# A change to a kernel

A Trainium2 kernel in raw Bass. Each change is traced through the code before it is run; then its result is given, and at the end why.

## The inputs

From the reference program:

~~~python
D_MODEL = 2048
BATCH = 1
SEQ = 256
DEPTH = 2
DEC_BATCH = 8
DEC_SEQ = 1
PAST_LEN = 2048
PAGE_SIZE = 128
N_EVEN = (DEPTH + 1) // 2
N_ODD = DEPTH // 2
HEAD_DIM = 128
H_A = D_MODEL // (2 * HEAD_DIM)
DK_A = HEAD_DIM
DV_A = HEAD_DIM
H_B = D_MODEL // (2 * HEAD_DIM)
DH_B = HEAD_DIM
MOBA_BLOCK = 256
MOBA_TOPK = 3
MOBA_QCHUNK = 16
ROT_DIM = DH_B // 4
ROPE_THETA = 500000.0
H_C = 8
DK_C = D_MODEL // H_C
DV_C = D_MODEL // H_C
RET_THETA = 10000.0
SCAN_CHUNK = 64
D_FF = 256 * ((8 * D_MODEL // 3 + 255) // 256)
CONV_W = 3
EPS = 1e-6
A_W = H_A * DK_A
B_W = H_B * DH_B
EVEN_IN = 4 * A_W + 3 * B_W
ODD_IN = 2 * H_C * DK_C + 2 * H_C * DV_C
PAGES_PER_BLOCK = MOBA_BLOCK // PAGE_SIZE
kernel_name = 'hgrn2_moba_retention_convffn_step'
_drawn_inputs = setup_inputs
def setup_inputs(seed: int = 0) -> dict:
    key = jax.random.key(seed)
    ks = jax.random.split(key, 24)
    f32 = jnp.float32
    n_pages = PAST_LEN // PAGE_SIZE
    used = DEC_BATCH * n_pages
    n_pool = used + max(1, used // 4)
    def nrm(k, shape, s):
        return jax.random.normal(k, shape, f32) * s
    perm = jax.random.permutation(ks[0], n_pool)
    page_table = perm[:used].reshape(DEC_BATCH, n_pages).astype(jnp.int32)
    return {
        'x_prompt': nrm(ks[1], (BATCH, SEQ, D_MODEL), 1.0),
        'x_sample': nrm(ks[2], (DEC_BATCH, DEC_SEQ, D_MODEL), 1.0),
        'cache_k': nrm(ks[3], (N_EVEN, n_pool, PAGE_SIZE, H_B, DH_B), 1.0),
        'cache_v': nrm(ks[4], (N_EVEN, n_pool, PAGE_SIZE, H_B, DH_B), 1.0),
        'page_table': page_table,
        'state_hgrn': nrm(ks[5], (N_EVEN, DEC_BATCH, H_A, DK_A, DV_A), 0.5),
        'state_ret': nrm(ks[6], (N_ODD, DEC_BATCH, H_C, DK_C, DV_C), 1.0),
        'state_conv': nrm(ks[7], (DEPTH, DEC_BATCH, CONV_W - 1, D_FF), 1.0),
        'norm_mix': 1.0 + nrm(ks[8], (DEPTH, D_MODEL), 0.05),
        'norm_ffn': 1.0 + nrm(ks[9], (DEPTH, D_MODEL), 0.05),
        'norm_final': 1.0 + nrm(ks[10], (D_MODEL,), 0.05),
        'w_in_even': nrm(ks[11], (N_EVEN, D_MODEL, EVEN_IN), D_MODEL ** -0.5),
        'w_out_even': nrm(ks[12], (N_EVEN, A_W + B_W, D_MODEL), (A_W + B_W) ** -0.5),
        'gn_hgrn': 1.0 + nrm(ks[13], (N_EVEN, A_W), 0.05),
        'lb_hgrn': nrm(ks[14], (N_EVEN, A_W), 0.5),
        'w_in_odd': nrm(ks[15], (N_ODD, D_MODEL, ODD_IN), D_MODEL ** -0.5),
        'w_out_odd': nrm(ks[16], (N_ODD, H_C * DV_C, D_MODEL), (H_C * DV_C) ** -0.5),
        'gn_ret': 1.0 + nrm(ks[17], (N_ODD, H_C * DV_C), 0.05),
        'w_ffn_in': nrm(ks[18], (DEPTH, D_MODEL, 2 * D_FF), D_MODEL ** -0.5),
        'conv_w': nrm(ks[19], (DEPTH, CONV_W, D_FF), CONV_W ** -0.5),
        'conv_b': nrm(ks[20], (DEPTH, D_FF), 0.01),
        'w_ffn_out': nrm(ks[21], (DEPTH, D_FF, D_MODEL), D_FF ** -0.5),
    }
def setup_inputs(seed=0):
    import zlib
    import numpy as np
    out = dict(_drawn_inputs(seed))
    spreads = {}
    factors = {'conv_b': 7.269}
    for name, (base, spread) in spreads.items():
        noise = np.random.default_rng([zlib.crc32(name.encode()), seed]).standard_normal(out[name].shape)
        drawn = base * np.exp(spread * noise) if base else spread * noise
        out[name] = jnp.asarray(drawn.astype(out[name].dtype))
    for name, factor in factors.items():
        out[name] = (out[name] * factor).astype(out[name].dtype)
    return out
~~~

## The kernel

This version passes the check below. Parts that the changes do not touch are left out, as marked.

~~~python
from contextlib import ExitStack
import numpy as np
import concourse.bass as bass
from concourse import mybir
F32 = mybir.dt.float32
F32R = mybir.dt.float32r
I32 = mybir.dt.int32
ALU = mybir.AluOpType
ACT = mybir.ActivationFunctionType
AX_X = mybir.AxisListType.X
P = 128
SEQ, DEC = 256, 8
TOK = SEQ + DEC
D_MODEL, D_FF = 2048, 5632
MT = D_MODEL // P
FT = D_FF // P
HEADS = 8
# ... lines 18 to 21 left out
CHUNK = 64
NCH = SEQ // CHUNK
LEVELS = 6
EPS = 1e-6
RK = 256
SLOTS = 8
UNIT = 4 * P
# ... lines 29 to 34 left out
V_GNH = 5 * MT
V_GNR = V_GNH + HEADS
# ... lines 37 to 39 left out
ZE = 7 * HEADS
Z_Q, Z_K, Z_V, Z_G = (2 * HEADS * n for n in range(4))
ZO = 8 * HEADS
class Steps:
    def __init__(self, sem, names):
        self.sem, self.names, self.K = sem, list(names), len(names)
        self.index = {n: k + 1 for k, n in enumerate(self.names)}
        assert len(self.index) == self.K
        self.next = 0
    def one(self, name):
        assert self.names[self.next % self.K] == name, (self.names[self.next % self.K], name)
        self.next += 1
        return 1
    def at(self, name, turn=0):
        return turn * self.K + self.index[name]
    def before(self, turn):
        return turn * self.K
class Phase:
    def __init__(self, kind, weights, first, tiles, ktu, src, t0):
        self.kind, self.w, self.first, self.n, self.ktu, self.src, self.t0 = kind, weights, first, tiles, ktu, src, t0
        self.u0 = 4 * t0
    def end(self):
        return self.t0 + self.n
def hybrid_step(nc, x_in, vecs, conv_state, w_even_in, w_even_out, w_odd_in, w_odd_out, w_f0_in, w_f0_o0, w_f0_o1,
# ... lines 64 to 67 left out
    with ctx:
        def sb(name, shape, dt=F32, stack=ctx):
            return stack.enter_context(nc.sbuf_tensor(name, shape, dt))
        def sem(name):
            return ctx.enter_context(nc.semaphore(name))
        raw = sb("raw", [P, SLOTS, UNIT])
        whi = sb("whi", [P, SLOTS, UNIT], F32R)
        wlo = sb("wlo", [P, SLOTS, UNIT], F32R)
        x = sb("x", [P, MT, TOK])
        hA = (sb("hA_hi", [P, MT, TOK], F32R), sb("hA_lo", [P, MT, TOK], F32R))
        vec = sb("vec", [P, V_ALL])
        rstd = sb("rstd", [P, TOK])
# ... lines 80 to 86 stand in the diff
            def se(name, shape, dt=F32):
                return sb(name, shape, dt, part)
            ze = se("ze", [P, ZE, TOK])
# ... lines 90 to 106 left out
            vs = se("vs", [P, HEADS, DEC])
# ... lines 108 to 124 left out
            with ExitStack() as sub:
# ... lines 126 to 129 left out
                t1 = sh("t1", [P, TOK])
                t2 = sh("t2", [P, TOK])
                lsg = sh("lsg", [P, TOK])
                ka = sh("ka", [P, TOK])
# ... lines 134 to 142 left out
                kv8 = sh("kv8", [8, 2 * P])
                qm = sh("qm", [P, 8, 8])
                so8 = sh("so8", [8, P])
# ... lines 146 to 152 left out
        with ExitStack() as part:
# ... lines 154 to 159 left out
            Sst = sq_("Sst", [P, NCH, P])
            S0 = sq_("S0", [P, DEC, P])
            vm8 = sq_("vm8", [8, 8, P])
            oT = sq_("oT", [P, TOK])
        with ExitStack() as part:
# ... lines 165 to 168 left out
            dmat = so("dmat", [P, 384])
# ... lines 170 to 173 left out
            r1 = so("r1", [P, TOK])
            r2 = so("r2", [P, TOK])
            qr = so("qr", [P, 2, TOK])
            kr = so("kr", [P, 2, TOK])
            vw = so("vw", [P, 2, TOK])
# ... lines 179 to 181 left out
            Sf = so("Sf", [P, 2, RK])
            R0 = so("R0", [P, 2, 2, 2, RK])
# ... lines 184 to 186 left out
            ro8 = so("ro8", [8, RK])
            roT = so("roT", [P, 2, TOK])
# ... lines 189 to 203 left out
        phases = []
# ... lines 205 to 207 left out
        E_IN = add("z_even", w_even_in, 0, ZE, 4, hA)
        E_OUT = add("out_norm_hB", w_even_out, 0, MT, 4, hA)
# ... lines 210 to 224 left out
        O_OUT = add("out_norm_hB", w_odd_out, 0, MT, 4, hA)
        F1 = ffn(w_f1_in, (w_f1_o0, w_f1_o1, w_f1_o2), "out_final")
        E_OUT.norm, F0[-1].norm, O_OUT.norm, F1[-1].norm = (1, V_FFN0), (2, V_MIX1), (3, V_FFN1), (4, V_FINAL)
        x_landed = sem("x_landed")
        const_landed = sem("const_landed")
# ... lines 230 to 238 stand in the diff
        ab_cleared = sem("ab_cleared")
        cst_landed, cout_stored = sem("cst_landed"), sem("cout_stored")
        RP = sem("rope_swapped")
        RV = Steps(sem("rope_vector"), ["cos", "sin", "add"])
# ... lines 243 to 246 left out
        kv_stored = sem("kv_stored")
        BV = Steps(sem("attn_vector"), ["masked", "max0", "max1", "negmax", "recip", "p0", "p1", "o_lo"])
        BA = Steps(sem("attn_scalar"), ["q", "v", "v_rows", "exp0", "exp1", "pT", "o_hi"])
        BP = Steps(sem("attn_tensor"), ["scores", "v_turned", "p_turned", "o"])
# ... lines 251 to 263 stand in the diff
        SV = Steps(sem("sel_vector"), SVn)
        SA = Steps(sem("sel_scalar"), ["own", "G", "exp", "oexp"])
        SP_ = Steps(sem("sel_tensor"), ["own", "gates", "mxT", "mxb", "den"])
        v_landed = [sem(f"v_landed{n}") for n in range(4)]
        v_used, v_saved = sem("v_used"), sem("v_saved")
        pb_ready, om_ready, o8_ready = sem("pb_ready"), sem("om_ready"), sem("o8_ready")
        TV = Steps(sem("tail_vector"), ["pv", "sum", "lo"])
        TA = Steps(sem("tail_scalar"), ["hi"])
# ... lines 272 to 282 stand in the diff
        consts = [(ident[:, :], c_ident), (eye8[:, :], c_eye8), (eye[:, :, :], c_eye), (cau[:, :], c_causal),
                  (ropeb[:, :, :], c_rope_b), (perm[:, :], c_perm)]
# ... lines 285 to 288 left out
        def tile(buf, t, a=0, b=TOK):
            return buf[:, bass.ds(t, 1), a:b].rearrange("p o n -> p (o n)")
        def col(t):
            return vec[:, bass.ds(t, 1)]
        ab_s = ab[:, PAD + SEQ:CONV_COLS].rearrange("p (b c) -> p b c", c=3)
        block = ctx.enter_context(nc.Block())
        @block.sync
# ... lines 296 to 318 stand in the diff
        @block.tensor
        def _(pe):
            mm, tr = nc.tensor.matmul, nc.tensor.transpose
            def stream_tile(p, i, j):
# ... lines 323 to 325 left out
                for k in range(4):
                    pe.wait_ge(lo_done, 8 * i + (p.u0 + 4 * j + k + 1))
                    for q in range(p.ktu):
                        kt, c = k * p.ktu + q, slice(q * P, (q + 1) * P)
                        hi, lo = whi[:, 4 * j + k, c], wlo[:, 4 * j + k, c]
                        first, last = kt == 0, kt == 4 * p.ktu - 1
# ... lines 332 to 353 left out
            def attention_head(h):
# ... lines 355 to 357 left out
                mm(m[0][:, P:384], qh[:, P:SEQ], tile(ze, h + Z_KB, 0, SEQ), start=False, stop=True,
                   skip_group_check=True).then_inc(BP.sem, BP.one("scores"))
# ... lines 360 to 367 left out
                mm(m[3][:, P:SEQ], vtok[:, 1, :], pT[:, SEQ:384], start=False, stop=True,
                   skip_group_check=True).then_inc(BP.sem, BP.one("o"))
            def hgrn_head(h):
# ... lines 371 to 394 left out
                pe.wait_ge(HV.sem, HV.at("s4", h))
# ... lines 396 to 403 left out
                pe.wait_ge(HV.sem, HV.at("qm", h))
                for k, w in enumerate("ab"):
                    mm(m[1 + k][:, :], kv8[:, 0:P], vm8[:, 4 * k:4 * k + 4, :], start=True, stop=True)\
                        .then_inc(HP.sem, HP.one(f"kv_{w}"))
                pe.wait_ge(HV.sem, HV.at(f"sn{DEC - 1}", h))
                for b in range(DEC):
# ... lines 410 to 416 stand in the diff
                pe.wait_ge(QV.sem, QV.before(h))
                pe.wait_ge(QV.sem, QV.at("kx2", h))
                for d in range(2):
                    mm(m[0][:, 0:SEQ], kr[:, d, 0:P], qr[:, d, 0:SEQ], start=(d == 0), stop=False, skip_group_check=True)
# ... lines 421 to 423 left out
                pe.wait_ge(QA.sem, QA.at("vw", h))
# ... lines 425 to 433 left out
                pe.wait_ge(QA.sem, QA.at("v_rows", h))
# ... lines 435 to 445 left out
                ins.then_inc(QP.sem, QP.one("sfin"))
# ... lines 447 to 451 left out
                for q in range(4):
                    pe.wait_ge(QV.sem, QV.at(f"vm{q}", h))
                    for d in range(2):
                        if q >= 1:
                            pe.wait_ge(QV.sem, QV.at(f"s{d}_{q - 1}", h))
                        mm(m[1 + d][:, :], rkv8[:, d * P:(d + 1) * P], rvm[:, :, :], start=True, stop=True)\
                            .then_inc(QP.sem, QP.one(f"kv{q}{d}"))
                    if q >= 1:
                        sample_out(q - 1)
                pe.wait_ge(QV.sem, QV.at("s1_3", h))
# ... lines 462 to 468 stand in the diff
                    ins = mm(m[2][:, 0:TOK], ones[:, :], roT[:, e, :], start=(e == 0), stop=(e == 1))
                ins.then_inc(QP.sem, QP.one("ssum"))
                pe.wait_ge(QA.sem, QA.at("square", h))
                for e in range(2):
                    ins = mm(m[3][:, 0:TOK], ones[:, :], kr[:, e, :], start=(e == 0), stop=(e == 1))
                ins.then_inc(QP.sem, QP.one("vsum"))
            def sample_out(q):
                for b in range(2):
                    for d in range(2):
                        ins = mm(m[0][0:8, 0:RK], rqm[:, d, 2 * q + b, :], R0[:, q % 2, b, d, :],
                                 start=(q == 0 and b == 0 and d == 0), stop=(q == 3 and b == 1 and d == 1))
# ... lines 480 to 486 stand in the diff
                stream_tile(E_IN, 0, j)
            stream(E_IN, 1, 4)
# ... lines 489 to 537 left out
            with pe.Fori(0, DEC) as b:
# ... lines 539 to 548 left out
                for h in range(HEADS):
                    ins = mm(m[2][:, h:h + 1], om[:, h * P:(h + 1) * P], ones[0:8, 0:1], start=(h == 0), stop=(h == HEADS - 1),
                             skip_group_check=True)
# ... lines 552 to 575 left out
        def _(act):
# ... lines 577 to 579 left out
            def hi_tile(p, i, j):
                for k in range(4):
                    if k % 2 == 0:
                        act.wait_ge(raw_landed[2 * j + k // 2], 16 * i + 16 * (p.u0 // 8 + 1))
                    if not (isinstance(i, int) and p.u0 + 8 * i == 0):
                        act.wait_ge(unit_used, 8 * i + (p.u0 + 4 * j + k + 1 - SLOTS))
# ... lines 586 to 594 stand in the diff
                    n, g = p.norm
                    act.wait_ge(tile_free, t + (p.t0 + 1))
                    if p.kind == "out_final":
                        act.wait_ge(NFV, t)
                        A(sq[:, :], tile(x, t), ACT.Square).then_inc(NFA, 1)
# ... lines 600 to 606 left out
                elif p.kind.startswith("ffn"):
                    pair = i + p.pair0
                    turn = pair + FT * p.layer
# ... lines 610 to 615 left out
                    A(sil[:, :], cv1[:, :], ACT.Silu).then_inc(FA.sem, FA.one("silu"))
# ... lines 617 to 633 left out
                A(vtok[:, :, :], m[1][:, 0:SEQ].rearrange("p (s e) -> p s e", s=2), ACT.Copy).then_inc(BA.sem, BA.one("v_rows"))
# ... lines 635 to 641 left out
                A(tile(hA[0], h + HEADS, 0, SEQ), m[3][:, 0:SEQ], ACT.Copy).then_inc(BA.sem, BA.one("o_hi"))
            def hgrn_head(h):
# ... lines 644 to 650 left out
                A(t1[:, :], t2[:, :], ACT.Ln, bias=1.0).then_inc(HA.sem, HA.one("ln"))
                act.wait_ge(HV.sem, HV.at("mxf", h))
                A(ka[:, :], t2[:, :], ACT.Exp, scale=-1.0).then_inc(HA.sem, HA.one("ka"))
# ... lines 654 to 659 left out
                A(hv[:, :, :], m[2][:, 0:SEQ].rearrange("p (s e) -> p s e", s=2), ACT.Copy).then_inc(HA.sem, HA.one("v_rows"))
# ... lines 661 to 668 left out
                A(kv8[:, :], m[0][0:8, 0:2 * P], ACT.Copy).then_inc(HA.sem, HA.one("kv8"))
                act.wait_ge(HP.sem, HP.at("so", h))
                A(so8[:, :], m[3][0:8, 0:P], ACT.Copy).then_inc(HA.sem, HA.one("so8"))
                A(oT[:, 0:SEQ], m[5][:, 0:SEQ], ACT.Copy).then_inc(HA.sem, HA.one("o_p"))
                act.wait_ge(HP.sem, HP.at("so_turned", h))
# ... lines 674 to 679 stand in the diff
                act.wait_ge(QV.sem, QV.before(h))
                act.wait_ge(QP.sem, QP.before(h))
                A(vw[:, :, :], zo[:, bass.ds(h * 2 + Z_V, 2), :], ACT.Copy).then_inc(QA.sem, QA.one("vw"))
                act.wait_ge(QP.sem, QP.at("v_turned", h))
                A(rv[:, :, :], m[1][:, :].rearrange("p (s e) -> p s e", s=2), ACT.Copy).then_inc(QA.sem, QA.one("v_rows"))
                act.wait_ge(QP.sem, QP.at("sfin", h))
                act.wait_ge(r_sf_stored, 16 * h)
                A(Sf[:, :, :], m[4][:, :].rearrange("p (d e) -> p d e", d=2), ACT.Copy).then_inc(QA.sem, QA.one("sfin"))
                act.wait_ge(QP.sem, QP.at("t8", h))
                A(rkv8[:, :], m[5][0:8, :], ACT.Copy).then_inc(QA.sem, QA.one("kv8"))
                act.wait_ge(QP.sem, QP.at("so", h))
                A(ro8[:, :], m[0][0:8, 0:RK], ACT.Copy).then_inc(QA.sem, QA.one("ro8"))
                A(roT[:, :, 0:SEQ], m[3][:, :].rearrange("p (e t) -> p e t", e=2), ACT.Copy).then_inc(QA.sem, QA.one("o_p"))
                act.wait_ge(QP.sem, QP.at("so_turned", h))
# ... lines 694 to 699 stand in the diff
            act.wait_ge(x_landed, 32)
            with act.Fori(0, MT) as t:
# ... lines 702 to 707 stand in the diff
                A(qm8[:, :], qt8[:, :], ACT.Copy, scale=eye8[:, bass.ds(b, 1)]).then_inc(q_picked, 1)
            def copy_query(b):
# ... lines 710 to 739 left out
            act.wait_ge(SV.sem, SV.at("vs"))
# ... lines 741 to 752 left out
            with act.Fori(0, DEC) as b:
                act.wait_ge(v_used, PAGES * b)
                A(Pb[:, :], S[:, bass.ds(b, 1), :, :].rearrange("p o g h -> p (o g h)"), ACT.Copy).then_inc(pb_ready, 1)
                act.wait_ge(o8_ready, b + 1)
                A(oS[:, :, bass.ds(b, 1)].rearrange("p h o -> p (h o)"), m[2][:, 0:HEADS], ACT.Copy).then_inc(v_saved, 1)
            act.wait_ge(TV.sem, TV.at("sum"))
            A(hA[0][:, HEADS:MT, SEQ:TOK], oS2[:, :, :], ACT.Copy).then_inc(TA.sem, TA.one("hi"))
# ... lines 760 to 770 stand in the diff
            act.wait_ge(tile_free, O_IN.end())
            with act.Fori(0, HEADS) as h:
                retention_head(h)
            act.wait_ge(QV.sem, QV.before(HEADS))
            act.wait_ge(r_s0_stored, 128 * HEADS)
# ... lines 776 to 787 stand in the diff
            def lo_tile(p, i, j):
                for k in range(4):
                    dve.wait_ge(hi_done, 8 * i + (p.u0 + 4 * j + k + 1))
                    n = p.ktu * P
                    v.tensor_tensor(wlo[:, 4 * j + k, 0:n], raw[:, 4 * j + k, 0:n], whi[:, 4 * j + k, 0:n].bitcast(F32),
# ... lines 793 to 797 left out
            def norm_tile(n, t, g, dst):
                dve.wait_ge(NA.sem, t * 2 + NA.at("hi", MT * n))
                v.scalar_tensor_tensor(out=tile(dst[1], t), in0=tile(x, t), scalar=col(t + g),
                                       in1=tile(dst[0], t).bitcast(F32), op0=ALU.mult, op1=ALU.subtract)\
                    .then_inc(NV.sem, NV.one("lo"))
                dve.wait_ge(NA.sem, t * 2 + NA.at("square", MT * n))
                dve.wait_ge(NV.sem, t * 2 + NV.at("lo", MT * n))
# ... lines 805 to 811 stand in the diff
                    dve.wait_ge(unit_used, 4 * t + (p.u0 + 4))
                bank = st[j]
                if p.kind.startswith("z_"):
                    v.tensor_tensor(tile(ze if p.kind == "z_even" else zo, t), bank[:, 0:TOK], rstd[:, :], ALU.mult)\
# ... lines 816 to 826 left out
                elif j == 0:
                    pair = i + p.pair0
                    turn = pair + FT * p.layer
# ... lines 830 to 844 left out
                else:
                    pair = i + p.pair0
                    turn = pair + FT * p.layer
                    dve.wait_ge(unit_used, 4 * t + (p.u0 + 4))
                    v.tensor_tensor(bt[:, :], bank[:, 0:TOK], rstd[:, :], ALU.mult).then_inc(tile_free, 1)
                    dve.wait_ge(FA.sem, FA.at("silu", turn))
# ... lines 851 to 854 left out
                    dst = hid1 if p.kind == "ffn_hid1" else hA
# ... lines 856 to 884 left out
                        v.tensor_tensor(z_, rt[:, 0, :], rt[:, 1, :], ALU.add).then_inc(RV.sem, RV.one("add"))
# ... lines 886 to 909 left out
                dve.wait_ge(BA.sem, BA.at("o_hi", h))
                v.tensor_tensor(tile(hA[1], h + HEADS, 0, SEQ), m[3][:, 0:SEQ], tile(hA[0], h + HEADS, 0, SEQ).bitcast(F32),
                                ALU.subtract).then_inc(BV.sem, BV.one("o_lo"))
            def hgrn_head(h):
                f = tile(ze, h + Z_FA)
                dve.wait_ge(HA.sem, HA.at("ln", h))
# ... lines 916 to 963 left out
                v.tensor_copy(Sst[:, 0, :], m[4][:, 0:P]).then_inc(HV.sem, HV.one("s1"))
# ... lines 965 to 969 left out
                dve.wait_ge(HA.sem, HA.at("kv8", h))
                v.tensor_tensor(vm8[:, :, :], kv8[:, None, P:2 * P].to_broadcast([8, 8, P]), eye8[:, :, None].to_broadcast([8, 8, P]),
                                ALU.mult).then_inc(HV.sem, HV.one("vm"))
                v.tensor_tensor(qm[:, :, :], ze[:, bass.ds(h + Z_QA, 1), SEQ:TOK].to_broadcast([P, 8, 8]), eye[:, :, :], ALU.mult)\
                    .then_inc(HV.sem, HV.one("qm"))
                dve.wait_ge(h_s0_landed, 16 * h + 16)
                for b in range(DEC):
                    if b % 4 == 0:
                        dve.wait_ge(HP.sem, HP.at("kv_a" if b == 0 else "kv_b", h))
                    v.scalar_tensor_tensor(out=S0[:, b, :], in0=S0[:, b, :], scalar=fg[:, b:b + 1],
                                           in1=m[1 + b // 4][:, (b % 4) * P:(b % 4 + 1) * P], op0=ALU.mult, op1=ALU.add)\
# ... lines 981 to 988 stand in the diff
                dve.wait_ge(HA.sem, HA.at("o_hi", h))
                v.tensor_tensor(tile(hA[1], h), t2[:, :], tile(hA[0], h).bitcast(F32), ALU.subtract).then_inc(HV.sem, HV.one("o_lo"))
# ... lines 991 to 1046 left out
            def retention_head(h):
# ... lines 1048 to 1074 left out
                ins.then_inc(QV.sem, QV.one("qm"))
                dve.wait_ge(QA.sem, QA.at("kv8", h))
                for q in range(4):
# ... lines 1078 to 1083 left out
                    for d in range(2):
                        dve.wait_ge(QP.sem, QP.at(f"kv{q}{d}", h))
                        v.scalar_tensor_tensor(out=R0[:, q % 2, :, d, :], in0=R0[:, q % 2, :, d, :], scalar=gam[:, bass.ds(h, 1)],
                                               in1=m[1 + d][:, :].rearrange("p (b e) -> p b e", b=2), op0=ALU.mult, op1=ALU.add)\
                            .then_inc(QV.sem, QV.one(f"s{d}_{q}"))
                dve.wait_ge(QP.sem, QP.at("ssum", h))
                v.tensor_scalar(r1[:, :], m[2][:, 0:TOK], 1.0 / RK, None, ALU.mult).then_inc(QV.sem, QV.one("mean"))
                dve.wait_ge(QV.sem, QV.at("mean", h))
                v.tensor_tensor(roT[:, :, :], roT[:, :, :], r1[:, None, :].to_broadcast([P, 2, TOK]), ALU.subtract)\
# ... lines 1093 to 1101 stand in the diff
                dve.wait_ge(QA.sem, QA.at("silu", h))
                v.tensor_tensor(qr[:, :, :], roT[:, :, :], vw[:, :, :], ALU.mult).then_inc(QV.sem, QV.one("gated"))
                dve.wait_ge(QA.sem, QA.at("o_hi", h))
# ... lines 1105 to 1111 stand in the diff
            with dve.Fori(0, MT) as t:
                norm_tile(0, t, V_MIX0, hA)
# ... lines 1114 to 1120 stand in the diff
                    evac(E_IN, i, j)
            dve.wait_ge(const_landed, 16 * N_CONST)
            dve.wait_ge(tile_free, HEADS)
# ... lines 1124 to 1155 left out
            v.tensor_copy(vs[:, :, :], ze[:, Z_VB:Z_VB + HEADS, SEQ:TOK]).then_inc(SV.sem, SV.one("vs"))
            dve.wait_ge(SV.sem, SV.at("vs"))
# ... lines 1158 to 1177 left out
            dve.wait_ge(TA.sem, TA.at("hi"))
            v.tensor_tensor(hA[1][:, HEADS:MT, SEQ:TOK], oS2[:, :, :], hA[0][:, HEADS:MT, SEQ:TOK].bitcast(F32), ALU.subtract)\
                .then_inc(TV.sem, TV.one("lo"))
            dve.wait_ge(kv_stored, 32)
            start_phase(E_OUT)
            body(E_OUT)
            turn_over(E_OUT, F0[0])
            def clear_pad(n):
# ... lines 1186 to 1199 stand in the diff
            dve.wait_ge(tile_free, O_IN.end())
            dve.wait_ge(oc_landed, 16 * 5)
            with dve.Fori(0, HEADS) as h:
                retention_head(h)
            dve.wait_ge(QV.sem, QV.before(HEADS))
            dve.wait_ge(QP.sem, QP.before(HEADS))
            dve.wait_ge(r_s0_stored, 128 * HEADS)
            dve.wait_ge(r_sf_stored, 16 * HEADS)
            start_phase(O_OUT)
# ... lines 1209 to 1233 stand in the diff
                if not first:
                    pool.wait_ge(used, b * PAGES + (g - 3))
                pool.dma_start(ring[:, g % 4, :], cache[bass.ds(page, 1), :, :].rearrange("o t n -> t (o n)"))\
# ... lines 1237 to 1245 left out
            pool.dma_start(vT_out, ze[:, Z_VB:Z_VB + HEADS, :]).then_inc(kv_stored, 16)
            pool.wait_ge(BV.sem, BV.before(HEADS))
            pool.wait_ge(BP.sem, BP.before(HEADS))
            pool.wait_ge(BA.sem, BA.before(HEADS))
            pool.wait_ge(SV.sem, SV.at("vs"))
# ... lines 1251 to 1266 stand in the diff
            pool.wait_ge(h_stored, 32 * HEADS)
            pool.dma_start(blk[:, :], c_blk).then_inc(sel_landed, 16)
            for g in range(PAGES):
                load_page(cache_v, vring, 0, g, v_landed, v_used, g < 4)
            with pool.Fori(1, DEC) as b:
                for g in range(PAGES):
                    load_page(cache_v, vring, b, g, v_landed, v_used, False)
# ... lines 1274 to 1327 stand in the diff
    return np.ascontiguousarray(w.reshape(2, k // 256, P, n // P, P).transpose(3, 0, 2, 1, 4)).reshape(n // P, 2, P, 2 * ktu * P)
def _columns(a):
# ... lines 1330 to 1375 left out
    A, B = 4 * HEADS * P, HEADS * P
# ... lines 1377 to 1414 left out
~~~

## The check

Each version is built for the chip and then run in the instruction-level simulator with its race detector on. The run must end, and the outputs must be finite and agree with the reference within bounds. A version can fail by a data race, a semaphore race, a deadlock, NaN or inf, wrong values, a read of memory that it has not written, or a refusal by the build. The simulator fills memory that was never written with NaN and refuses most reads of bytes that still belong to an earlier tile. The race detector takes semaphore waits and drains, with what follows from them, as order. Queue order serves between TensorE's matmuls and transposes, except in the row-tile case below; on another engine it does not order a compute instruction's write after an earlier compute instruction's read, whatever the distance. It also counts as data races, when nothing orders them, two engines on one PSUM bank and 32-partition quadrant, reads included; two matmuls from different row tiles of one tiling mode into one bank and quadrant; and two Pool instructions in which different Q7 cores both read or both write the same 16 partitions, the cores being counted from each operand's start partition. A wait on an engine's compute instruction covers its earlier compute instructions. Most reads of SBUF or PSUM bytes last written under another tensor's name are refused, padding included.

## Change 1, to the kernel above

~~~diff
--- before.py
+++ after.py
@@ -80,7 +80,7 @@
         acc = sb("acc", [P, TOK])
         sq = sb("sq", [P, TOK])
         var = sb("var", [P, TOK])
-        minus_half = sb("minus_half", [P, TOK])
+        root_tmp = sb("root_tmp", [P, TOK])
         ones = sb("ones", [P, P])
         ident = sb("ident", [P, P])
         with ExitStack() as part:
@@ -230,9 +230,11 @@
         raw_landed = [sem(f"raw_landed{n}") for n in range(SLOTS // 2)]
         hi_done, lo_done, unit_used, tile_free = sem("hi_done"), sem("lo_done"), sem("unit_used"), sem("tile_free")
         consts_set = sem("consts_set")
-        acc_cleared, norm_summed, var_ready, rstd_ready = sem("acc_cleared"), sem("norm_summed"), sem("var_ready"), sem("rstd_ready")
+        acc_cleared, norm_summed = sem("acc_cleared"), sem("norm_summed")
         NV = Steps(sem("norm_vector"), ["lo", "sum"])
-        NA = Steps(sem("norm_scalar"), ["hi", "square"])
+        NA = Steps(sem("norm_scalar"), ["square", "hi"])
+        IV = Steps(sem("root_vector"), ["var", "n1", "n2", "rstd"])
+        IA = Steps(sem("root_scalar"), ["ln", "rough"])
         FV = Steps(sem("ffn_vector"), ["a_prompt", "c1", "c2", "c3", "u_prompt", "u_sample", "hid_lo"])
         FA = Steps(sem("ffn_scalar"), ["history", "new_p", "new_s", "silu", "hid_hi"])
         y_ready, y_stored = sem("y_ready"), sem("y_stored")
@@ -251,13 +253,12 @@
         HV = Steps(sem("hgrn_vector"),
                    ["ls", "mxf", "g1", "sg", "i1", "ir", "va", "cum"] + [f"d{l}{s}" for l in range(LEVELS) for s in "lr"]
                    + ["qe0", "ke0", "pr0a", "pr0b", "att0", "qe1", "ke1", "pr1a", "pr1b", "att1", "dk", "kd", "qdec",
-                      "s1", "s2", "s3", "s4", "vm", "qm"] + [f"sn{b}" for b in range(DEC)] + ["var", "og", "gated", "o_lo"])
+                      "s1", "s2", "s3", "s4", "vm", "qm"] + [f"sn{b}" for b in range(DEC)] + ["var", "n1", "n2", "rstd", "og", "gated", "o_lo"])
         HA = Steps(sem("hgrn_scalar"),
                    ["abs", "exp", "ln", "ka", "fg", "eg", "ei", "levels", "v_rows", "dke", "k_rows", "ebl", "eb", "kv8", "so8",
-                    "o_p", "o_s", "square", "o_hi"])
+                    "o_p", "o_s", "square", "lnv", "rough", "o_hi"])
         HP = Steps(sem("hgrn_tensor"),
                    ["lev0", "lev1", "v_turned", "k_turned", "U", "o", "t8", "kv_a", "kv_b", "so", "so_turned", "ssum"])
-        h_rstd = sem("h_rstd")
         h_s0_landed, h_stored = sem("h_s0_landed"), sem("h_stored")
         SVn = (["qk", "vs", "clear_cmp", "rank0"] + [f"{w}{i}" for i in range(BLOCKS) for w in (("gt", "ge", "add") if 0 < i < BLOCKS - 1 else (("ge", "add") if i == 0 else ("gt", "add")))]
                + ["keep", "minus", "bias", "tmax", "rmax", "diag", "mxa", "shift", "oshift", "tsum", "den", "rden", "p", "po"])
@@ -272,11 +273,10 @@
         QV = Steps(sem("ret_vector"),
                    [f"{w}{s}" for w in "qk" for s in ("a", "b", "x1", "c", "d", "x2")]
                    + ["att", "k0", "k1", "qm"] + [f"{w}{q}" for q in range(4) for w in ("vm", "s0_", "s1_")]
-                   + ["mean", "oc", "var", "og", "gated", "o_lo"])
-        QA = Steps(sem("ret_scalar"), ["vw", "v_rows", "sfin", "kv8", "ro8", "o_p", "o_s", "square", "silu", "o_hi"])
+                   + ["mean", "oc", "var", "n1", "n2", "rstd", "og", "gated", "o_lo"])
+        QA = Steps(sem("ret_scalar"), ["vw", "v_rows", "sfin", "kv8", "ro8", "o_p", "o_s", "square", "lnv", "rough", "silu", "o_hi"])
         QP = Steps(sem("ret_tensor"), ["att", "v_turned", "k_turned", "o", "sfin", "t8"] + [f"kv{q}{d}" for q in range(4) for d in range(2)]
                    + ["so", "so_turned", "ssum", "vsum"])
-        r_rstd = sem("r_rstd")
         r_s0_landed, r_s0_stored, r_sf_stored, dm_landed = [sem("r_s0_landed0"), sem("r_s0_landed1")], sem("r_s0_stored"), sem("r_sf_stored"), sem("dm_landed")
         r_so = sem("ret_pairs_multiplied")
         NFV, NFA = sem("final_sum"), sem("final_square")
@@ -296,23 +296,68 @@
         def _(sp):
             sp.dma_start(x[:, :, :], x_in).then_inc(x_landed, 16)
             sp.dma_start(vec[:, :], vecs).then_inc(x_landed, 16)
-            def load_pair(p, i, peeled=False):
+            def hgrn_states():
+                sp.wait_ge(BV.sem, BV.before(HEADS))
+                sp.wait_ge(BP.sem, BP.before(HEADS))
+                sp.wait_ge(BA.sem, BA.before(HEADS))
+                sp.wait_ge(kv_stored, 32)
+                sp.wait_ge(SV.sem, SV.at("vs"))
+                with sp.Fori(0, HEADS) as h:
+                    load = state_hgrn[:, bass.ds(h, 1), :, :].rearrange("b o d e -> d (b o) e")
+                    stored, used = sp.snap(32 * h), sp.snap(HP.before(h))
+                    sp.wait_ge(h_stored, stored)
+                    sp.wait_ge(HP.sem, used)
+                    sp.dma_start(S0[:, :, :], load).then_inc(h_s0_landed, 16)
+                    sp.wait_ge(HV.sem, HV.at("s4", h))
+                    sp.dma_start(hgrn_p_out[bass.ds(h, 1), :, :].rearrange("o d e -> d (o e)"), Sst[:, NCH - 1, :]).then_inc(h_stored, 16)
+                    sp.wait_ge(HV.sem, HV.at(f"sn{DEC - 1}", h))
+                    sp.dma_start(hgrn_s_out[:, bass.ds(h, 1), :, :].rearrange("b o d e -> d (b o) e"), S0[:, :, :]).then_inc(h_stored, 16)
+            def retention_states():
+                with sp.Fori(0, HEADS) as h:
+                    sp.wait_ge(QV.sem, QV.before(h))
+                    sp.dma_start(dmat[:, :], c_decay[bass.ds(h, 1), :, :].rearrange("o p n -> p (o n)")).then_inc(dm_landed, 16)
+                    def load_state(q):
+                        for b in range(2):
+                            sp.dma_start(R0[:, q % 2, b, :, :],
+                                         state_ret[2 * q + b, bass.ds(h, 1), :, :].rearrange("o (d p) e -> p (o d) e", p=P))\
+                                .then_inc(r_s0_landed[q % 2], 16)
+                    used, stored = sp.snap(QP.before(h)), sp.snap(128 * h)
+                    sp.wait_ge(QP.sem, used)
+                    sp.wait_ge(r_s0_stored, stored)
+                    load_state(0)
+                    load_state(1)
+                    sp.wait_ge(QA.sem, QA.at("sfin", h))
+                    sp.dma_start(ret_p_out[bass.ds(h, 1), :, :].rearrange("o (d p) e -> p (o d) e", p=P), Sf[:, :, :])\
+                        .then_inc(r_sf_stored, 16)
+                    for q in range(4):
+                        sp.wait_ge(QV.sem, QV.at(f"s1_{q}", h))
+                        for b in range(2):
+                            sp.dma_start(ret_s_out[2 * q + b, bass.ds(h, 1), :, :].rearrange("o (d p) e -> p (o d) e", p=P),
+                                         R0[:, q % 2, b, :, :]).then_inc(r_s0_stored, 16)
+                        if q < 2:
+                            stored, used = sp.snap(128 * h + 32 * (q + 1)), sp.snap(3 * h + q + 1)
+                            sp.wait_ge(r_s0_stored, stored)
+                            sp.wait_ge(r_so, used)
+                            load_state(q + 2)
+            def load_pair(p, i):
                 for half in range(4):
                     n = p.ktu * P
-                    src = p.w[bass.ds(p.first + 2 * i + half // 2, 1), half % 2, :, :].rearrange("o p n -> p (o n)")
-                    if not peeled:
-                        sp.wait_ge(lo_done, p.u0 + 8 * i + 2 * half + 2 - SLOTS)
-                    dst = raw[:, 2 * half:2 * half + 2, 0:n]
-                    sp.dma_start(dst, src.rearrange("p (s n) -> p s n", s=2)).then_inc(raw_landed[half], 16)
-            load_pair(phases[0], 0, peeled=True)
+                    row = i * 2 + (p.first + half // 2)
+                    if not (isinstance(i, int) and p is phases[0] and i == 0):
+                        row = row if isinstance(i, int) else sp.snap(row)
+                        sp.wait_ge(lo_done, i * 8 + (p.u0 + 2 * half + 2 - SLOTS))
+                    src = p.w[bass.ds(row, 1), half % 2, :, :].rearrange("o p (s n) -> p (o s) n", s=2)
+                    sp.dma_start(raw[:, 2 * half:2 * half + 2, 0:n], src).then_inc(raw_landed[half], 16)
             for p in phases:
-                with sp.Fori(1 if p is phases[0] else 0, p.n // 2) as i:
-                    for half in range(4):
-                        n = p.ktu * P
-                        row = sp.snap(i * 2 + (p.first + half // 2))
-                        sp.wait_ge(lo_done, i * 8 + (p.u0 + 2 * half + 2 - SLOTS))
-                        src = p.w[bass.ds(row, 1), half % 2, :, :].rearrange("o p (s n) -> p (o s) n", s=2)
-                        sp.dma_start(raw[:, 2 * half:2 * half + 2, 0:n], src).then_inc(raw_landed[half], 16)
+                peeled = p is E_IN or p is E_OUT or p is O_OUT
+                if peeled:
+                    load_pair(p, 0)
+                if p is E_OUT:
+                    hgrn_states()
+                if p is O_OUT:
+                    retention_states()
+                with sp.Fori(1 if peeled else 0, p.n // 2) as i:
+                    load_pair(p, i)
             sp.wait_ge(y_ready, MT)
             sp.dma_start(y_out, x[:, :, :]).then_inc(y_stored, 16)
             sp.wait_ge(y_stored, 16)
@@ -410,7 +455,7 @@
                     ins = mm(m[3][0:8, 0:P], qm[:, b, :], S0[:, b, :], start=(b == 0), stop=(b == DEC - 1))
                 ins.then_inc(HP.sem, HP.one("so"))
                 pe.wait_ge(HA.sem, HA.at("so8", h))
-                tr(m[4][:, 0:8], so8[:, :], ident[0:8, 0:8]).then_inc(HP.sem, HP.one("so_turned"))
+                mm(m[4][:, 0:8], so8[:, :], ident[0:8, 0:8], start=True, stop=True).then_inc(HP.sem, HP.one("so_turned"))
                 pe.wait_ge(HA.sem, HA.at("square", h))
                 mm(m[0][:, 0:TOK], ones[:, :], t1[:, :], start=True, stop=True).then_inc(HP.sem, HP.one("ssum"))
             def retention_head(h):
@@ -462,7 +507,8 @@
                 sample_out(3).then_inc(QP.sem, QP.one("so"))
                 pe.wait_ge(QA.sem, QA.at("ro8", h))
                 for e in range(2):
-                    ins = tr(m[1][:, e * 8:(e + 1) * 8], ro8[:, e * P:(e + 1) * P], ident[0:8, 0:8])
+                    ins = mm(m[1][:, e * 8:(e + 1) * 8], ro8[:, e * P:(e + 1) * P], ident[0:8, 0:8], start=(e == 0), stop=(e == 1),
+                             skip_group_check=True)
                 ins.then_inc(QP.sem, QP.one("so_turned"))
                 pe.wait_ge(QA.sem, QA.at("o_s", h))
                 for e in range(2):
@@ -480,7 +526,7 @@
                 if q < 3:
                     ins.then_inc(r_so, 1)
                 return ins
-            pe.wait_ge(consts_set, 2)
+            pe.wait_ge(consts_set, 1)
             pe.wait_ge(const_landed, 16 * N_CONST)
             norm_sum(0)
             for j in range(2):
@@ -586,9 +632,14 @@
                     n = p.ktu * P
                     A(whi[:, 4 * j + k, 0:n], raw[:, 4 * j + k, 0:n], ACT.Copy).then_inc(hi_done, 1)
             def norm_tile(n, t, g, dst):
-                A(tile(dst[0], t), tile(x, t), ACT.Copy, scale=col(t + g)).then_inc(NA.sem, NA.one("hi"))
                 act.wait_ge(NV.sem, t * 2 + NV.before(MT * n))
                 A(sq[:, :], tile(x, t), ACT.Square).then_inc(NA.sem, NA.one("square"))
+                A(tile(dst[0], t), tile(x, t), ACT.Copy, scale=col(t + g)).then_inc(NA.sem, NA.one("hi"))
+            def rough_root(n):
+                act.wait_ge(IV.sem, IV.at("var", n))
+                A(sq[:, :], var[:, :], ACT.Ln).then_inc(IA.sem, IA.one("ln"))
+                act.wait_ge(IA.sem, IA.at("ln", n))
+                A(rstd[:, :], sq[:, :], ACT.Exp, scale=-0.5).then_inc(IA.sem, IA.one("rough"))
             def evac(p, i, j):
                 t = 2 * i + j
                 if p.kind.startswith("out_"):
@@ -674,6 +725,10 @@
                 A(oT[:, SEQ:TOK], m[4][:, 0:8], ACT.Copy).then_inc(HA.sem, HA.one("o_s"))
                 act.wait_ge(HA.sem, HA.at("o_s", h))
                 A(t1[:, :], oT[:, :], ACT.Square).then_inc(HA.sem, HA.one("square"))
+                act.wait_ge(HV.sem, HV.at("var", h))
+                A(t2[:, :], lsg[:, :], ACT.Ln).then_inc(HA.sem, HA.one("lnv"))
+                act.wait_ge(HA.sem, HA.at("lnv", h))
+                A(t1[:, :], t2[:, :], ACT.Exp, scale=-0.5).then_inc(HA.sem, HA.one("rough"))
                 act.wait_ge(HV.sem, HV.at("gated", h))
                 A(tile(hA[0], h), t2[:, :], ACT.Copy).then_inc(HA.sem, HA.one("o_hi"))
             def retention_head(h):
@@ -694,6 +749,10 @@
                 A(roT[:, :, SEQ:TOK], m[1][:, 0:16].rearrange("p (e t) -> p e t", e=2), ACT.Copy).then_inc(QA.sem, QA.one("o_s"))
                 act.wait_ge(QV.sem, QV.at("oc", h))
                 A(kr[:, :, :], roT[:, :, :], ACT.Square).then_inc(QA.sem, QA.one("square"))
+                act.wait_ge(QV.sem, QV.at("var", h))
+                A(r1[:, :], r2[:, :], ACT.Ln).then_inc(QA.sem, QA.one("lnv"))
+                act.wait_ge(QA.sem, QA.at("lnv", h))
+                A(qr[:, 0, :], r1[:, :], ACT.Exp, scale=-0.5).then_inc(QA.sem, QA.one("rough"))
                 A(vw[:, :, :], zo[:, bass.ds(h * 2 + Z_G, 2), :], ACT.Silu).then_inc(QA.sem, QA.one("silu"))
                 act.wait_ge(QV.sem, QV.at("gated", h))
                 A(hA[0][:, bass.ds(h * 2, 2), :], qr[:, :, :], ACT.Copy).then_inc(QA.sem, QA.one("o_hi"))
@@ -702,6 +761,7 @@
                 norm_tile(0, t, V_MIX0, hA)
             for j in range(2):
                 hi_tile(E_IN, 0, j)
+            rough_root(0)
             act.wait_ge(const_landed, 16 * N_CONST)
             def pick_query(b):
                 act.wait_ge(q_spread, b)
@@ -760,11 +820,13 @@
             act.wait_ge(kv_stored, 32)
             body(E_OUT)
             turn_over(E_OUT, F0[0])
+            rough_root(1)
             for a, b in zip(F0, F0[1:] + [O_IN]):
                 if a is F0[0]:
                     act.wait_ge(cst_landed, 16)
                 body(a)
                 turn_over(a, b)
+            rough_root(2)
             act.wait_ge(cout_stored, 16)
             body(O_IN)
             turn_over(O_IN, O_OUT)
@@ -776,12 +838,13 @@
             act.wait_ge(r_sf_stored, 16 * HEADS)
             body(O_OUT)
             turn_over(O_OUT, F1[0])
+            rough_root(3)
             for a, b in zip(F1, F1[1:] + [None]):
                 if a is F1[0]:
                     act.wait_ge(cst_landed, 32)
                 body(a)
                 turn_over(a, b)
-            act.wait_ge(rstd_ready, 5)
+            rough_root(4)
         @block.vector
         def _(dve):
             v = nc.vector
@@ -805,7 +868,19 @@
                 v.tensor_tensor(acc[:, :], acc[:, :], sq[:, :], ALU.add).then_inc(NV.sem, NV.one("sum"))
             def norm_factor(n):
                 dve.wait_ge(norm_summed, n + 1)
-                v.tensor_scalar(var[:, :], m[5][:, 0:TOK], 1.0 / D_MODEL, EPS, ALU.mult, ALU.add).then_inc(var_ready, 1)
+                v.tensor_scalar(var[:, :], m[5][:, 0:TOK], 1.0 / D_MODEL, EPS, ALU.mult, ALU.add).then_inc(IV.sem, IV.one("var"))
+            def refine(root, square, a, b, count, steps, turn):
+                v.scalar_tensor_tensor(out=a, in0=square, scalar=-0.5, in1=root, op0=ALU.mult, op1=ALU.mult)\
+                    .then_inc(count.sem, count.one(steps[0]))
+                dve.wait_ge(count.sem, count.at(steps[0], turn))
+                v.tensor_tensor(b, a, root, ALU.mult).then_inc(count.sem, count.one(steps[1]))
+                dve.wait_ge(count.sem, count.at(steps[1], turn))
+                v.scalar_tensor_tensor(out=root, in0=b, scalar=1.5, in1=root, op0=ALU.add, op1=ALU.mult)\
+                    .then_inc(count.sem, count.one(steps[2]))
+            def norm_root(n):
+                dve.wait_ge(IA.sem, IA.at("rough", n))
+                refine(rstd[:, :], var[:, :], sq[:, :], root_tmp[:, :], IV, ("n1", "n2", "rstd"), n)
+                dve.wait_ge(IV.sem, IV.at("rstd", n))
             def evac(p, i, j):
                 t = 2 * i + j
                 if not p.kind.startswith("ffn") or j == 0:
@@ -981,8 +1056,10 @@
                         .then_inc(HV.sem, HV.one(f"sn{b}"))
                 dve.wait_ge(HP.sem, HP.at("ssum", h))
                 v.tensor_scalar(lsg[:, :], m[0][:, 0:TOK], 1.0 / P, EPS, ALU.mult, ALU.add).then_inc(HV.sem, HV.one("var"))
-                dve.wait_ge(h_rstd, h + 1)
-                v.scalar_tensor_tensor(out=t1[:, :], in0=oT[:, :], scalar=col(h + V_GNH), in1=lsg[:, :], op0=ALU.mult, op1=ALU.mult)\
+                dve.wait_ge(HA.sem, HA.at("rough", h))
+                refine(t1[:, :], lsg[:, :], t2[:, :], ka[:, :], HV, ("n1", "n2", "rstd"), h)
+                dve.wait_ge(HV.sem, HV.at("rstd", h))
+                v.scalar_tensor_tensor(out=t1[:, :], in0=oT[:, :], scalar=col(h + V_GNH), in1=t1[:, :], op0=ALU.mult, op1=ALU.mult)\
                     .then_inc(HV.sem, HV.one("og"))
                 dve.wait_ge(HV.sem, HV.at("og", h))
                 v.tensor_tensor(t2[:, :], t1[:, :], sg[:, :], ALU.mult).then_inc(HV.sem, HV.one("gated"))
@@ -1093,9 +1170,11 @@
                     .then_inc(QV.sem, QV.one("oc"))
                 dve.wait_ge(QP.sem, QP.at("vsum", h))
                 v.tensor_scalar(r2[:, :], m[3][:, 0:TOK], 1.0 / RK, EPS, ALU.mult, ALU.add).then_inc(QV.sem, QV.one("var"))
-                dve.wait_ge(r_rstd, h + 1)
+                dve.wait_ge(QA.sem, QA.at("rough", h))
+                refine(qr[:, 0, :], r2[:, :], r1[:, :], qr[:, 1, :], QV, ("n1", "n2", "rstd"), h)
+                dve.wait_ge(QV.sem, QV.at("rstd", h))
                 for e in range(2):
-                    ins = v.scalar_tensor_tensor(out=roT[:, e, :], in0=roT[:, e, :], scalar=col(h * 2 + (V_GNR + e)), in1=r1[:, :],
+                    ins = v.scalar_tensor_tensor(out=roT[:, e, :], in0=roT[:, e, :], scalar=col(h * 2 + (V_GNR + e)), in1=qr[:, 0, :],
                                                  op0=ALU.mult, op1=ALU.mult)
                 ins.then_inc(QV.sem, QV.one("og"))
                 dve.wait_ge(QV.sem, QV.at("og", h))
@@ -1105,7 +1184,6 @@
                 v.tensor_tensor(hA[1][:, bass.ds(h * 2, 2), :], qr[:, :, :], hA[0][:, bass.ds(h * 2, 2), :].bitcast(F32), ALU.subtract)\
                     .then_inc(QV.sem, QV.one("o_lo"))
             v.memset(ones[:, :], 1.0).then_inc(consts_set, 1)
-            v.memset(minus_half[:, :], -0.5).then_inc(consts_set, 1)
             clear_sum(0)
             dve.wait_ge(acc_cleared, 1)
             dve.wait_ge(x_landed, 32)
@@ -1114,7 +1192,7 @@
             norm_factor(0)
             for j in range(2):
                 lo_tile(E_IN, 0, j)
-            dve.wait_ge(rstd_ready, 1)
+            norm_root(0)
             with dve.Fori(0, 4) as i:
                 for j in range(2):
                     lo_tile(E_IN, i + 1, j)
@@ -1186,14 +1264,14 @@
                 v.memset(ab[:, 0:PAD], 0.0).then_inc(ab_cleared, 1)
                 dve.wait_ge(ab_cleared, n)
             norm_factor(1)
-            dve.wait_ge(rstd_ready, 2)
+            norm_root(1)
             clear_pad(1)
             for a, b in zip(F0, F0[1:] + [O_IN]):
                 start_phase(a)
                 body(a)
                 turn_over(a, b)
             norm_factor(2)
-            dve.wait_ge(rstd_ready, 3)
+            norm_root(2)
             dve.wait_ge(cout_stored, 16)
             body(O_IN)
             turn_over(O_IN, O_OUT)
@@ -1209,25 +1287,20 @@
             body(O_OUT)
             turn_over(O_OUT, F1[0])
             norm_factor(3)
-            dve.wait_ge(rstd_ready, 4)
+            norm_root(3)
             clear_pad(2)
             for a, b in zip(F1, F1[1:] + [None]):
                 start_phase(a)
                 body(a)
                 turn_over(a, b)
             norm_factor(4)
-            dve.wait_ge(rstd_ready, 5)
+            norm_root(4)
             with dve.Fori(0, MT) as t:
                 v.scalar_tensor_tensor(out=tile(x, t), in0=tile(x, t), scalar=col(t + V_FINAL), in1=rstd[:, :],
                                        op0=ALU.mult, op1=ALU.mult).then_inc(y_ready, 1)
         @block.gpsimd
         def _(pool):
-            def inverse_root(dst, src, done):
-                return nc.gpsimd.tensor_tensor(dst, src, minus_half[:, :], ALU.pow).then_inc(done, 1)
             pool.dma_start(pt[:, :], page_table).then_inc(pt_landed, 16)
-            pool.wait_ge(consts_set, 2)
-            pool.wait_ge(var_ready, 1)
-            inverse_root(rstd[:, :], var[:, :], rstd_ready)
             pool.wait_ge(pt_landed, 16)
             def load_page(cache, ring, b, g, landed, used, first):
                 page = pool.snap(pool.value_load(pt[0:1, bass.ds(b * PAGES + g, 1)], min_val=0, max_val=cache.shape[0] - 1))
@@ -1251,16 +1324,6 @@
             pool.wait_ge(kv_stored, 32)
             pool.dma_start(levm[:, :, :], c_level).then_inc(hc_landed, 16)
             pool.dma_start(reset[:, :], c_reset).then_inc(hc_landed, 16)
-            with pool.Fori(0, HEADS) as h:
-                pool.wait_ge(h_stored, 32 * h)
-                pool.wait_ge(HP.sem, HP.before(h))
-                pool.dma_start(S0[:, :, :], state_hgrn[:, bass.ds(h, 1), :, :].rearrange("b o d e -> d (b o) e")).then_inc(h_s0_landed, 16)
-                pool.wait_ge(HV.sem, HV.at("s4", h))
-                pool.dma_start(hgrn_p_out[bass.ds(h, 1), :, :].rearrange("o d e -> d (o e)"), Sst[:, NCH - 1, :]).then_inc(h_stored, 16)
-                pool.wait_ge(HV.sem, HV.at(f"sn{DEC - 1}", h))
-                pool.dma_start(hgrn_s_out[:, bass.ds(h, 1), :, :].rearrange("b o d e -> d (b o) e"), S0[:, :, :]).then_inc(h_stored, 16)
-                pool.wait_ge(HV.sem, HV.at("var", h))
-                inverse_root(lsg[:, :], lsg[:, :], h_rstd)
             pool.wait_ge(HV.sem, HV.before(HEADS))
             pool.wait_ge(HP.sem, HP.before(HEADS))
             pool.wait_ge(HA.sem, HA.before(HEADS))
@@ -1274,54 +1337,21 @@
             pool.wait_ge(TV.sem, TV.before(1))
             pool.wait_ge(kv_stored, 32)
             pool.dma_start(cst[:, :, :], conv_state[0]).then_inc(cst_landed, 16)
-            pool.wait_ge(var_ready, 2)
-            inverse_root(rstd[:, :], var[:, :], rstd_ready)
             pool.wait_ge(FA.sem, FA.before(FT))
             pool.dma_start(conv_out[0], cout[:, :, :]).then_inc(cout_stored, 16)
-            pool.wait_ge(var_ready, 3)
-            inverse_root(rstd[:, :], var[:, :], rstd_ready)
             pool.wait_ge(cout_stored, 16)
             pool.wait_ge(FV.sem, FV.before(FT))
             for dst, src in ((ropec[:, :, :], c_rope_c), (sdec[:, :, :], c_sdec), (gam[:, :], c_gamma), (reye8[:, :], c_eye8),
                              (reye[:, :, :], c_eye)):
                 pool.dma_start(dst, src).then_inc(oc_landed, 16)
-            with pool.Fori(0, HEADS) as h:
-                pool.wait_ge(QV.sem, QV.before(h))
-                pool.dma_start(dmat[:, :], c_decay[bass.ds(h, 1), :, :].rearrange("o p n -> p (o n)")).then_inc(dm_landed, 16)
-                def load_state(q):
-                    for b in range(2):
-                        pool.dma_start(R0[:, q % 2, b, :, :],
-                                       state_ret[2 * q + b, bass.ds(h, 1), :, :].rearrange("o (d p) e -> p (o d) e", p=P))\
-                            .then_inc(r_s0_landed[q % 2], 16)
-                pool.wait_ge(QP.sem, QP.before(h))
-                pool.wait_ge(r_s0_stored, 128 * h)
-                load_state(0)
-                load_state(1)
-                pool.wait_ge(QA.sem, QA.at("sfin", h))
-                pool.dma_start(ret_p_out[bass.ds(h, 1), :, :].rearrange("o (d p) e -> p (o d) e", p=P), Sf[:, :, :]).then_inc(r_sf_stored, 16)
-                for q in range(4):
-                    pool.wait_ge(QV.sem, QV.at(f"s1_{q}", h))
-                    for b in range(2):
-                        pool.dma_start(ret_s_out[2 * q + b, bass.ds(h, 1), :, :].rearrange("o (d p) e -> p (o d) e", p=P),
-                                       R0[:, q % 2, b, :, :]).then_inc(r_s0_stored, 16)
-                    if q < 2:
-                        pool.wait_ge(r_s0_stored, 128 * h + 32 * (q + 1))
-                        pool.wait_ge(r_so, 3 * h + q + 1)
-                        load_state(q + 2)
-                pool.wait_ge(QV.sem, QV.at("var", h))
-                inverse_root(r1[:, :], r2[:, :], r_rstd)
             pool.wait_ge(QA.sem, QA.before(HEADS))
             pool.wait_ge(QV.sem, QV.before(HEADS))
             pool.wait_ge(QP.sem, QP.before(HEADS))
             pool.wait_ge(r_s0_stored, 128 * HEADS)
             pool.wait_ge(r_sf_stored, 16 * HEADS)
             pool.dma_start(cst[:, :, :], conv_state[1]).then_inc(cst_landed, 16)
-            pool.wait_ge(var_ready, 4)
-            inverse_root(rstd[:, :], var[:, :], rstd_ready)
             pool.wait_ge(FA.sem, FA.before(2 * FT))
             pool.dma_start(conv_out[1], cout[:, :, :]).then_inc(cout_stored, 16)
-            pool.wait_ge(var_ready, 5)
-            inverse_root(rstd[:, :], var[:, :], rstd_ready)
             pool.wait_ge(cout_stored, 32)
 def _tiles(w, ktu):
     k, n = w.shape
~~~

### Trace

1. Hunks in order.
 - Buffers: `minus_half` becomes `root_tmp`, same [P, TOK].
 - Semaphores: `var_ready`, `rstd_ready`, `h_rstd` and `r_rstd` go. `IV` and `IA` come. `NA` order is now square, hi. HV and QV gain n1, n2, rstd; HA and QA gain lnv, rough.
 - sync: gains `hgrn_states`, `retention_states` and a shared `load_pair`.
 - tensor: two `tr` become `mm` (m[4], m[1]); the `consts_set` wait is 1.
 - scalar: `norm_tile` reordered, `rough_root` (sq, rstd), Ln/Exp in both heads (t2, t1; r1, qr).
 - vector: `refine`, `norm_root`, both heads' root steps, one memset fewer.
 - gpsimd: pow operations, state loops and `var_ready` waits removed.

2. Step names against issue order. `one` asserts the order while building. HV: var, n1, n2, rstd, og, gated, o_lo, as coded. HA: square, lnv, rough, o_hi. QA: square, lnv, rough, silu, o_hi; silu is issued after rough. IV: var in `norm_factor`, then three in `refine`. IA: ln, rough. All match; the left-out out_norm evacuation lines cannot be checked for further `NA.one` calls.

3. `norm_tile` reordering. For n=0, t=0 ACT waits NV >= 0, squares (NA=1), writes hi (NA=2). DVE waits NA >= 2, writes lo, waits NA >= 1 and NV lo, sums (NV=2). For t=1 ACT waits NV >= 2; at t=15 it waits 30. Could hi waiting on the previous sum close a cycle? Sum t-1 needs only square t-1 and lo t-1, issued earlier on both engines. No cycle.

4. `rough_root(0)`. ACT issues hi of the first pair, then waits IV >= 1. DVE sets var after `norm_summed`, issues lo, then waits IA >= 2. PE's `norm_sum(0)` precedes its first `stream_tile`. For n=1 the waits are IV >= 5 and IA >= 4; for n=4, IV >= 17 and IA >= 10. ACT and DVE place these calls at matching points. Nothing hangs.

5. Buffers of the norm root. ACT's Ln writes sq, last read by DVE's sum, which precedes var on DVE; the IV wait covers it. ACT's Exp waits IA ln, then writes rstd; DVE's earlier rstd readers also precede var. `refine` writes sq after `rough`, so ACT's read is over. n2 waits n1, and the last operation waits n2. The value is y(1.5 - 0.5 v y²), a correct Newton step. Next var write: n1's read is closed by DVE's own n1 wait.

6. Next ACT write of sq, in E_OUT tile 0. `NV.before(MT)` = 32 was met before the root, so it does not cover n2's read of sq. Does anything? `act.wait_ge(tile_free, t + (p.t0 + 1))` comes first, and that increment is a DVE evacuation issued after `norm_root(0)`. A wait on an engine's compute instruction covers its earlier compute instructions, so the read is ordered. The out_final branch has the same wait.

7. hgrn head. ACT waits HV var. DVE's var follows HP ssum, which follows PE's read of t1 and all earlier PE work; PE had waited for sn7, covering earlier DVE reads of ka and t2. Ln(lsg)→t2, wait, Exp→t1, wait rough, n1→t2, n2→ka, rstd→t1. ka is [P, TOK], as is t2. og multiplies oT by t1 in place after the rstd wait; gated overwrites t2 after n2 was waited for. In the next head ACT writes ka only after HV mxf of that head, which covers n2.

8. retention head. r1 held the mean; oc read it before var. Exp writes qr[:, 0, :], whose PE readers precede vsum, waited for before var. `refine` uses r2, r1, qr[:, 1, :]. og reads qr[:, 0, :]; gated rewrites qr only after QV og, whose increment is on the second of the two operations. Silu later on ACT only delays gated. Shapes are all [P, TOK].

9. The two matmuls. so8 [8, P] as stationary against ident [8, 8] gives so8ᵀ, [P, 8]. m[4] has start=True. In m[1], e=0 clears the bank's bits and writes columns 0:8; e=1 has start=False and columns 8:16 are clear, so it overwrites. The Trainium skill (PSUM) states exactly this: without first_mm, a clear bit means overwrite. The earlier m[1] values were read by DVE before s1_3, which PE waited for.

10. sync order. E_IN: pair 0 unwaited, pairs 1 to 27 with lo_done >= 8i + 2·half - 6 (2 at i=1, half=0). Then E_OUT pair 0, whose last wait is lo_done >= u0 = 224. Could `hgrn_states` withhold something needed earlier? All E_IN pairs are issued already, and `body(E_OUT)` with its pair 1 follows the heads on DVE. The lines fixing hgrn after E_IN's end on PE are left out. O_OUT is alike: ACT visibly waits `O_IN.end()` before the heads.

11. hgrn states. The gates BV, BP, BA, kv_stored 32 and SV vs are those the gpsimd queue waited for. h=0 waits 0 and 0; h=3 waits h_stored 96; h=7 waits 224, two stores of 16 per head. The S0 load waits `HP.before(h)` and the stores. Pool still waits h_stored 256 before reusing memory.

12. retention states. At h=0 the QV, QP and stored waits are 0. Is R0 then free of FFN data? O_OUT pair 0 waits lo_done up to `O_OUT.u0`; those DVE instructions include body(O_IN), after DVE's `cout_stored` 16 wait. DVE's FFN work and the conv store are thus covered. At h=0, r_s0_stored is waited for at 32 and 64, r_so at 1 and 2; at h=7, 928 and 960, r_so 22 and 23. Each wait on a load or store semaphore asks for the whole count issued on it so far.

13. Removed gpsimd waits. `var_ready` 3 stood before the oc table loads; now FV.before(FT) and cout_stored gate them. Could a table overwrite something F0's last output phase uses? Printed lines send FFN hidden tiles to hid1 or hA; hA is global, and every hid write and its ACT partner precede FV's last step. The allocation lines that would show more are left out. The other removed waits have FA, QA or QV waits beside them. `consts_set` now reaches 1 and PE waits 1.

14. Weighing. The riskiest new access is sync's first dmat and R0 load, with zero-valued counts, closed by lo_done at `O_OUT.u0` behind DVE's `cout_stored` wait. Next is sq reuse, closed by tile_free. No fault follows from the printed lines; the remaining doubt lies in the left-out aliasing and in the earlier table loads. The forecast is a pass.

Verdict before the run: it passes the check (chance of passing: 84 in 100).

### Result

The version passed the check.

## Why change 1 passed

A near version failed with a data race:

~~~text
RaceCondition: Single-core race (core 0)
WRITE(S0) without proper synchronization with prior op READ(ze) which is DVE instruction #2495, but this WRITE is only synchronized with DVE instructions through #2494. The current op is SDMA packets on HWDGE queue of SP (qSPDynamicHW) engines 0,1,2,3,4,5,6,7,8,9,10,11,12,13,14,15 (#118 on engine 0).
Prior Instruction I-7463 : DVE TensorTensor wait:S[attn_vector]>=64 out=[dt.float32@qk_set:[[64, 128], [1, 64]]] in=[dt.float32@ze_set+256:[[14784, 128], [264, 8], [1, 8]], dt.float32@ze_set+2368:[[14784, 128], [264, 8], [1, 8]]] op=AluOpType.mult  update:S[sel_vector]++1
[cut]
~~~

From that version to this one:

~~~diff
--- before.py
+++ after.py
@@ -302,8 +302,10 @@
                 sp.wait_ge(BA.sem, BA.before(HEADS))
                 sp.wait_ge(kv_stored, 32)
+                sp.wait_ge(SV.sem, SV.at("vs"))
                 with sp.Fori(0, HEADS) as h:
                     load = state_hgrn[:, bass.ds(h, 1), :, :].rearrange("b o d e -> d (b o) e")
-                    sp.wait_ge(h_stored, 32 * h)
-                    sp.wait_ge(HP.sem, HP.before(h))
+                    stored, used = sp.snap(32 * h), sp.snap(HP.before(h))
+                    sp.wait_ge(h_stored, stored)
+                    sp.wait_ge(HP.sem, used)
                     sp.dma_start(S0[:, :, :], load).then_inc(h_s0_landed, 16)
                     sp.wait_ge(HV.sem, HV.at("s4", h))
@@ -320,6 +322,7 @@
                                          state_ret[2 * q + b, bass.ds(h, 1), :, :].rearrange("o (d p) e -> p (o d) e", p=P))\
                                 .then_inc(r_s0_landed[q % 2], 16)
-                    sp.wait_ge(QP.sem, QP.before(h))
-                    sp.wait_ge(r_s0_stored, 128 * h)
+                    used, stored = sp.snap(QP.before(h)), sp.snap(128 * h)
+                    sp.wait_ge(QP.sem, used)
+                    sp.wait_ge(r_s0_stored, stored)
                     load_state(0)
                     load_state(1)
@@ -333,6 +336,7 @@
                                          R0[:, q % 2, b, :, :]).then_inc(r_s0_stored, 16)
                         if q < 2:
-                            sp.wait_ge(r_s0_stored, 128 * h + 32 * (q + 1))
-                            sp.wait_ge(r_so, 3 * h + q + 1)
+                            stored, used = sp.snap(128 * h + 32 * (q + 1)), sp.snap(3 * h + q + 1)
+                            sp.wait_ge(r_s0_stored, stored)
+                            sp.wait_ge(r_so, used)
                             load_state(q + 2)
             def load_pair(p, i):
~~~

The risky move is the first S0 load going from the Pool queue to sync. At h=0 the waits on `h_stored` and `HP.before(h)` ask for 0, so only the gates above the loop hold that DMA back.

The message shows that S0 is written over bytes that DVE still reads as `ze`. The reader is the instruction that multiplies two `ze` slices into qk and raises sel_vector, the "qk" step. It starts at attn_vector >= 64, which is `BV.before(HEADS)` = 8 x 8. The near version's sync queue had the BV wait, but not one on SV. BV at 64 orders DVE only up to the attention heads, which fits "only synchronized with DVE instructions through #2494" with the read at #2495.

The line that decides it is `sp.wait_ge(SV.sem, SV.at("vs"))`. "vs" comes after "qk" in SVn, and by the check's rule a wait on an engine's compute instruction covers its earlier compute instructions, so both the qk read and the `vs` copy out of `ze` are done before S0 lands. The Pool queue has the same wait, `pool.wait_ge(SV.sem, SV.at("vs"))`; the old loop stood behind it. The snapped wait values in the same hunk keep the same numbers, so likely they do not bear on this race; no run separates them.

The trace in hindsight. The forecast was right. Step 11 decided it: it lists "SV vs" among the gates carried over from the gpsimd queue, the line whose absence made the near version race. It does not say that the S0 load lands on bytes read as `ze`, nor that BV at 64 stops one instruction short, so the cause is only partly reached. One sentence of step 13 is false: it says that the other removed waits have FA, QA or QV waits beside them, but Pool's first `var_ready` wait, for 1, stood beside waits on `consts_set` and `pt_landed` only; the run shows no harm from its removal. The counts in steps 4, 10, 11 and 12 recompute as written. Steps 2, 10 and 13 leaned on left-out lines; the pass settles their doubts for the simulator: the `NA` order, the placement of the hgrn heads and the early table loads. The chip was not run.

To carry over. When a DMA loop moves to another queue, carry over every wait that stood before it on the old queue unless a wait on the new queue already covers it, and check whether the waits ahead of its first-trip load are all for 0, since then those waits do not protect the bytes that its destination shares with an earlier tensor; for S0 here the waits before the loop do.
